# A change to a kernel

A Trainium2 kernel in Tile for eight cores. Each change is traced through the code before it is run; then its result is given, and at the end why.

## The inputs

From the reference program:

~~~python
D_MODEL = 1024
BATCH = 1
SEQ = 2048
DEPTH = 1
EXPAND = 2
D_MIX = EXPAND * D_MODEL
D_CONV = D_MIX // 2
D_LRU = D_MIX - D_CONV
N_CONV_HEADS = 8
N_LRU_HEADS = 16
LRU_HEAD_DIM = D_LRU // N_LRU_HEADS
SHORT_CONV_WIDTH = 3
LRU_CONV_WIDTH = 4
RG_LRU_C = 8.0
RMS_EPS = 1e-6
IN_COLS = 4 * D_CONV + 2 * D_LRU
kernel_name = "hymba_shortconv_rglru_hybrid"
_drawn_inputs = setup_float32
def setup_float32(seed: int = 0) -> dict:
    key = jax.random.key(0)
    ks = jax.random.split(key, 16)
    f32 = jnp.float32
    x = jax.random.normal(ks[0], (BATCH, SEQ, D_MODEL), f32)
    ln_g = 1.0 + 0.02 * jax.random.normal(ks[1], (D_MODEL,), f32)
    w_in = jax.random.normal(ks[2], (D_MODEL, IN_COLS), f32) * D_MODEL ** -0.5
    conv_w = jax.random.normal(ks[3], (SHORT_CONV_WIDTH, D_CONV), f32) * SHORT_CONV_WIDTH ** -0.5
    lru_conv_w = jax.random.normal(ks[4], (LRU_CONV_WIDTH, D_LRU), f32) * LRU_CONV_WIDTH ** -0.5
    lru_conv_b = 0.02 * jax.random.normal(ks[5], (D_LRU,), f32)
    w_a = jax.random.normal(ks[6], (N_LRU_HEADS, LRU_HEAD_DIM, LRU_HEAD_DIM), f32) * LRU_HEAD_DIM ** -0.5
    b_a = 0.02 * jax.random.normal(ks[7], (D_LRU,), f32)
    w_i = jax.random.normal(ks[8], (N_LRU_HEADS, LRU_HEAD_DIM, LRU_HEAD_DIM), f32) * LRU_HEAD_DIM ** -0.5
    b_i = 0.02 * jax.random.normal(ks[9], (D_LRU,), f32)
    a_init = jax.random.uniform(ks[10], (D_LRU,), f32, minval=0.9, maxval=0.999)
    lam = jnp.log(a_init) - jnp.log1p(-a_init)
    conv_out_g = 1.0 + 0.02 * jax.random.normal(ks[11], (D_CONV,), f32)
    lru_out_g = 1.0 + 0.02 * jax.random.normal(ks[12], (D_LRU,), f32)
    w_out = jax.random.normal(ks[13], (D_MIX, D_MODEL), f32) * D_MIX ** -0.5
    final_g = 1.0 + 0.02 * jax.random.normal(ks[14], (D_MODEL,), f32)
    return {"x": x, "ln_g": ln_g, "w_in": w_in, "conv_w": conv_w,
            "lru_conv_w": lru_conv_w, "lru_conv_b": lru_conv_b,
            "w_a": w_a, "b_a": b_a, "w_i": w_i, "b_i": b_i, "lam": lam,
            "conv_out_g": conv_out_g, "lru_out_g": lru_out_g,
            "w_out": w_out, "final_g": final_g}
def setup_float32(seed=0):
    import zlib
    import numpy as np
    out = dict(_drawn_inputs(seed))
    spreads = {}
    factors = {'ln_g': 2.87,
     'b_a': 8.0,
     'b_i': 8.0,
     'conv_out_g': 32.34,
     'lru_out_g': 32.691,
     'final_g': 8.26,
     'lru_conv_b': 3.058}
    for name, (base, spread) in spreads.items():
        noise = np.random.default_rng([zlib.crc32(name.encode()), seed]).standard_normal(out[name].shape)
        drawn = base * np.exp(spread * noise) if base else spread * noise
        out[name] = __import__('jax').numpy.asarray(drawn.astype(out[name].dtype))
    for name, factor in factors.items():
        out[name] = (out[name] * factor).astype(out[name].dtype)
    return out
def setup_inputs():
    return {k: jnp.asarray(v).astype(jnp.bfloat16) for k, v in setup_float32(0).items()}
~~~

## The kernel

This version passes the check below.

~~~python
from contextlib import ExitStack
import ml_dtypes
import numpy as np
import concourse.bass as bass
from concourse import mybir
from concourse.libnrt import PhysicalAddress, get_dma_mask_from_physical, logical_to_physical_core_id
ACT = mybir.ActivationFunctionType
ALU = mybir.AluOpType
AX = mybir.AxisListType
BF = mybir.dt.bfloat16
F32 = mybir.dt.float32
NLE = "natural_log_exp_and_others"
SILU = "silu_and_others"
ALL8 = [list(range(8))]
def input_shard_spec():
    return {"x": (None, ("core_a", "core_b", "hbm"), None)}
def constants():
    ca = np.zeros((128, 384), np.float32)
    ca[:, :128] = np.eye(128)
    ca[:, 128:256] = 1.0 / 128
    for h in range(2):
        ca[h * 64:h * 64 + 64, 256 + h * 64:320 + h * 64] = 1.0 / 64
    ct = np.zeros((8, 32), np.float32)
    for r in range(8):
        for i in range(8):
            ct[r, i] = 1.0 if (0 < i < r) else 0.0
            ct[r, 8 + i] = 0.0 if (i < r or i == 0) else 1.0
            ct[r, 16 + i] = 1.0 if i < r else 0.0
            ct[r, 24 + i] = 1.0 if i == r - 1 else 0.0
    return ca.astype(ml_dtypes.bfloat16), ct
def kernel(tc, ins, outs):
    nc = tc.nc
    pe, dve, act, pl, sp = nc.tensor, nc.vector, nc.scalar, nc.gpsimd, nc.sync
    ca, ct = constants()
    ca_d = nc.inline_tensor(ca, name="const_a")
    ct_d = nc.inline_tensor(ct, name="const_t")
    x2 = ins["x"].rearrange("b s d -> (b s) d")
    out2 = outs[0].rearrange("b s d -> (b s) d")
    w_in, w_out = ins["w_in"], ins["w_out"]
    with ExitStack() as st:
        E = mybir.EngineType
        st.enter_context(tc.manual_schedule(engines={E.PE, E.Activation, E.Pool, E.SP}))
        P = st.enter_context(tc.sbuf_pool(name="P", bufs=1))
        R = st.enter_context(tc.sbuf_pool(name="R", bufs=2))
        PS = st.enter_context(tc.psum_pool(name="PS", bufs=6))
        PG = st.enter_context(tc.psum_pool(name="PG", bufs=2))
        def T(name, shape, dt=BF, tag=None):
            return P.tile(shape, dt, name=name, tag=tag or name)
        def psum(name, dt=F32, n=512):
            return PS.tile([128, n], dt, name=name, tag="ps")
        def psg(name):
            return PG.tile([128, 512], F32, name=name, tag="pg")
        xt = [T(f"x{i}", [128, 1024]) for i in range(2)]
        cat = T("cat", [128, 384])
        lgr = T("lgr", [8, 128])
        rows = T("rows", [104, 128])
        sp.dma_start(out=xt[0][:], in_=x2[0:128, :])
        act.dma_start(out=xt[1][:], in_=x2[128:256, :])
        sp.dma_start(out=cat[:], in_=ca_d[:, :])
        act.dma_start(out=lgr[:], in_=ins["ln_g"].rearrange("(j p) -> j p", p=128))
        off = {}
        r0 = 0
        for nm, n in (("lam", 8), ("lru_conv_w", 32), ("lru_conv_b", 8), ("b_a", 8), ("b_i", 8), ("conv_w", 24),
                      ("conv_out_g", 8), ("lru_out_g", 8)):
            src = ins[nm]
            src = src.rearrange("k (j p) -> (k j) p", p=128) if len(src.shape) == 2 else src.rearrange("(j p) -> j p", p=128)
            pl.dma_start(out=rows[r0:r0 + n, :], in_=src)
            off[nm] = r0
            r0 += n
        wgc = T("wgc", [128, 4, 8, 256], tag="big0")
        wxl = T("wxl", [128, 4, 8, 256], tag="big1")
        wgl = T("wgl", [128, 4, 8, 256])
        wc1 = T("wc1", [128, 2, 8, 512])
        wcv = [[T(f"wc{q}{i}", [128, 8, 512]) for i in range(2)] if q != 1 else [wc1[:, 0], wc1[:, 1]] for q in range(3)]
        loads = []
        def after(ins, other):
            tc.add_manual_dep(ins.ins, other.ins.name,
                              mybir.DependencyInfo(mybir.DependencyClass.Sync, mybir.DependencyReason.DATA))
        def big_load(out, in_):
            ins = sp.dma_start(out=out, in_=in_)
            if len(loads) >= 3:
                after(ins, loads[-3])
            loads.append(ins)
        def wload(t, col, n):
            big_load(t, w_in[:, col:col + n].rearrange("(k p) c -> p k c", p=128))
        for p in range(4):
            wload(wgc[:, p], 3072 + 256 * p, 256)
        pid = sp.partition_id()
        tab = T("tab", [128, 32], F32)
        wload(wxl[:, 0], 4096, 256)
        sp.dma_start(out=tab[:], in_=ct_d[bass.ds(pid, 1), :].squeeze(0).partition_broadcast(128))
        wag = T("wag", [128, 8, 128])
        wig = T("wig", [128, 8, 128])
        zz = T("zz", [128, 512], tag="m1")
        dve.memset(zz[:], 0.0)
        dve.memset(wag[:].bitcast(mybir.dt.uint32), 0)
        dve.memset(wig[:].bitcast(mybir.dt.uint32), 0)
        for s in range(2):
            for w, t in (("w_a", wag), ("w_i", wig)):
                sp.dma_start(out=t[s * 64:(s + 1) * 64, :, s * 64:(s + 1) * 64],
                             in_=ins[w].rearrange("(j s) d e -> s d j e", s=2)[s])
        for p in range(1, 4):
            wload(wxl[:, p], 4096 + 256 * p, 256)
        fg = T("fg", [128, 1024])
        for i in range(2):
            for q, col in ((1, 1024), (2, 2048), (0, 0)):
                for c in range(2):
                    wload(wcv[q][i][:, :, 256 * c:256 * c + 256], col + 512 * i + 256 * c, 256)
        for p in range(4):
            wload(wgl[:, p], 5120 + 256 * p, 256)
        woa = T("woa", [128, 2, 4, 1024], tag="big0")
        wo = [woa[:, 0], woa[:, 1]] + [T(f"wo{i}", [128, 4, 1024])[:] for i in (2, 3)]
        def wo_load(i):
            for c in range(2):
                r = i * 512 + c * 256
                big_load(wo[i][:, 2 * c:2 * c + 2, :], w_out[r:r + 256, :].rearrange("(k p) d -> p k d", p=128))
        wo_load(0)
        wo_load(1)
        ident = cat[:, 0:128]
        act.preload_act_table_set(NLE)
        epst = T("epst", [128, 2], F32)
        dve.memset(epst[:, 0:1], 1e-6)
        dve.memset(epst[:, 1:2], 1e-18)
        warm = psg("warm")
        xT = T("xT", [128, 8, 260])
        ss = T("ss", [128, 8], F32)
        scr = T("scr", [128, 1024])
        xn = [T(f"xnn{i}", [128, 1024], tag=f"xn{i}") for i in range(2)]
        lng = T("lng", [128, 8], F32)
        def ln_stats(i):
            act.activation(scr[:, 0:512], xt[i][:, 0:512], ACT.Square, scale=1.0 / 32, accum_out=ss[:, 4 * i:4 * i + 1])
            dve.scalar_tensor_tensor(scr[:, 512:1024], xt[i][:, 512:1024], 1.0 / 1024, xt[i][:, 512:1024],
                                     ALU.mult, ALU.mult, accum_out=ss[:, 4 * i + 1:4 * i + 2])
            dve.tensor_scalar(ss[:, 4 * i + 1:4 * i + 2], ss[:, 4 * i + 1:4 * i + 2], 1e-6, None, ALU.add)
            act.activation(ss[:, 4 * i + 2:4 * i + 3], ss[:, 4 * i:4 * i + 1], ACT.Ln, bias=ss[:, 4 * i + 1:4 * i + 2])
            act.activation(ss[:, 4 * i + 3:4 * i + 4], ss[:, 4 * i + 2:4 * i + 3], ACT.Exp, scale=-0.5)
        tps = {}
        def ln_transpose(i):
            dve.tensor_scalar(xn[i][:], xt[i][:], ss[:, 4 * i + 3:4 * i + 4], None, ALU.mult)
            tp = tps[i] = PS.tile([128, 8, 128], BF, name="tp", tag="ps")
            for k in range(8):
                pe.transpose(tp[:, k, :], xn[i][:, k * 128:(k + 1) * 128], ident)
        def ln_evac(i):
            lo = 4 + i * 128
            tp = tps[i]
            for k0, k1 in ((0, 3), (3, 5)):
                dve.tensor_tensor(xT[:, k0:k1, lo:lo + 128], tp[:, k0:k1],
                                  lng[:, k0:k1].unsqueeze(2).to_broadcast([128, k1 - k0, 128]), ALU.mult)
            for k in (5, 6, 7):
                act.activation(xT[:, k, lo:lo + 128], tp[:, k, :], ACT.Copy, scale=lng[:, k:k + 1])
        def warm_up(n):
            for _ in range(n):
                pe.matmul(warm[:], lhsT=zz[:, 0:128], rhs=zz[:], start=True, stop=True)
        warm_up(9)
        ln_stats(0)
        pl0 = psg("pl0")
        pl0b = pl0[:].bitcast(BF)
        pe.transpose(pl0b[:, 0:8], lgr[:], ident[0:8, 0:8])
        dve.tensor_copy(lng[:], pl0b[:, 0:8])
        ln_stats(1)
        ln_transpose(0)
        warm_up(4)
        ln_transpose(1)
        warm_up(2)
        ln_evac(0)
        ln_evac(1)
        hx = T("hx", [128, 8, 4])
        dve.tensor_copy(hx[:], xT[:, :, 256:260])
        evh = T("evh", [128, 8, 32])
        with tc.collective(replica_groups=ALL8, shared_outs=[evh[:]], sems=1) as cc:
            inc = cc.remote_dma_broadcast_einops(evh[:], hx[:].rearrange("p k f -> p (k f)"), remote_sem=cc.sems[0],
                                                 repeat="R p f -> S p R f")
            cc.wait_inc(cc.sems[0], inc, acquire=[evh[:]])
        sgc = T("sgc", [128, 8, 256])
        gps = {}
        def g_mm(w, p, lo, n):
            for t in range(2):
                for k in range(8):
                    pe.matmul(gps[p][:, t * 256 + lo:t * 256 + lo + n], lhsT=w[:, p, k, t * 128:(t + 1) * 128],
                              rhs=xT[:, k, 4 + lo:4 + lo + n], start=(k == 0), stop=(k == 7))
        def g_silu(p, sg):
            act.activation(sg[:, 2 * p:2 * p + 2, :], gps[p][:].rearrange("p (t s) -> p t s", t=2), ACT.Silu)
        for p in range(2):
            gps[p] = psum("gps")
            g_mm(wgc, p, 0, 128)
        for p in range(2):
            g_mm(wgc, p, 128, 128)
        pp = psg("pp")
        ppb = pp[:].bitcast(BF)
        pe.transpose(ppb[:, 0:104], rows[:], ident[0:104, 0:104])
        prm = T("prm", [128, 104], F32)
        dve.tensor_copy(prm[:], ppb[:, 0:104])
        def pcol(nm, idx):
            return prm[:, off[nm] + idx:off[nm] + idx + 1]
        lam = prm[:, off["lam"]:off["lam"] + 8]
        ls = T("ls", [128, 8, 8], F32)
        L = lambda i: ls[:, i, :]
        s4 = T("s4", [128, 8], F32)
        hba = T("hba", [128, 16], F32)
        dve.tensor_scalar(L(7), lam, -1.0, None, ALU.mult)
        dve.tensor_tensor(L(0), lam, L(7), ALU.max)
        act.activation(L(1), L(0), ACT.Exp, scale=-1.0)
        dve.tensor_scalar(L(2), L(1), 1.0, None, ALU.add)
        act.activation(L(3), L(2), ACT.Ln)
        act.preload_act_table_set(SILU)
        dve.tensor_scalar(L(4), L(2), -1.0, None, ALU.add)
        dve.tensor_tensor(L(4), L(1), L(4), ALU.subtract)
        dve.reciprocal(L(5), L(2))
        dve.tensor_tensor(L(4), L(4), L(5), ALU.mult)
        dve.tensor_scalar(L(7), L(7), 0.0, None, ALU.max)
        dve.tensor_tensor(L(4), L(4), L(7), ALU.add)
        dve.tensor_tensor(L(3), L(3), L(4), ALU.add)
        dve.tensor_scalar(s4[:], L(3), -4.0, None, ALU.mult)
        dve.tensor_scalar(hba[:], prm[:, off["b_a"]:off["b_a"] + 16], 0.5, None, ALU.mult)
        for p in range(2):
            g_silu(p, sgc)
        for p in range(2, 4):
            gps[p] = psum("gps")
            g_mm(wgc, p, 0, 256)
            g_silu(p, sgc)
        for j in range(8):
            pl.tensor_scalar(sgc[:, j, :], sgc[:, j, :], pcol("conv_out_g", j), 0.0, ALU.mult, ALU.add)
        htmp = T("htmp", [128, 32, 8])
        dve.tensor_tensor(htmp[:], evh[:].rearrange("p r f -> p f r"),
                          tab[:, 24:32].unsqueeze(1).to_broadcast([128, 32, 8]), ALU.mult)
        with nc.allow_low_precision("one nonzero term"):
            dve.tensor_reduce(xT[:, :, 0:4], htmp[:].rearrange("p (k f) r -> p k f r", f=4), AX.X, ALU.add)
        la = T("la", [128, 8, 256], F32)
        t2 = T("t2", [128, 8, 256], F32)
        iu = T("iu", [128, 8, 256])
        rsum = T("rsum", [128, 8], F32)
        pxs, ubs = {}, {}
        def pe_x(j):
            pxs[j] = psum("px")
            for k in range(8):
                pe.matmul(pxs[j][:, 0:260], lhsT=wxl[:, j // 2, k, (j % 2) * 128:(j % 2 + 1) * 128], rhs=xT[:, k, :],
                          start=(k == 0), stop=(k == 7))
        def u_taps(j):
            px = pxs[j]
            u32 = R.tile([128, 256], F32, name="u32", bufs=3)
            act.activation(u32[:], px[:, 1:257], ACT.Identity, scale=pcol("lru_conv_w", j), bias=pcol("lru_conv_b", j))
            for k in (1, 2):
                dve.scalar_tensor_tensor(u32[:], px[:, 1 + k:257 + k], pcol("lru_conv_w", k * 8 + j), u32[:], ALU.mult, ALU.add)
            ubs[j] = R.tile([128, 256], BF, name="ub", bufs=3)
            dve.scalar_tensor_tensor(ubs[j][:], px[:, 4:260], pcol("lru_conv_w", 24 + j), u32[:], ALU.mult, ALU.add)
        def gates(j):
            pg = psg("pg")
            pe.matmul(pg[:, 0:256], lhsT=wag[:, j, :], rhs=ubs[j][:], start=True, stop=True)
            pe.matmul(pg[:, 256:512], lhsT=wig[:, j, :], rhs=ubs[j][:], start=True, stop=True)
            rt = R.tile([128, 256], F32, name="rt")
            act.activation(rt[:], pg[:, 0:256], ACT.Tanh, scale=0.5, bias=hba[:, j:j + 1], accum_out=rsum[:, j:j + 1])
            it = R.tile([128, 256], BF, name="it")
            act.activation(it[:], pg[:, 256:512], ACT.Tanh, scale=0.5, bias=hba[:, 8 + j:9 + j])
            pl.tensor_scalar(la[:, j, :], rt[:], s4[:, j:j + 1], s4[:, j:j + 1], ALU.mult, ALU.add)
            if j % 2 == 0:
                i1 = R.tile([128, 256], F32, name="i1", bufs=1)
                pl.tensor_scalar(i1[:], it[:], 1.0, 1.0, ALU.mult, ALU.add)
                pl.tensor_tensor(iu[:, j, :], i1[:], ubs[j][:], ALU.mult)
            else:
                dve.scalar_tensor_tensor(iu[:, j, :], it[:], 1.0, ubs[j][:], ALU.add, ALU.mult)
        cs = T("cs", [128, 8, 260])
        y_t = T("y_t", [128, 8, 256])
        sqc = T("sqc", [128, 8, 256], tag="sq")
        cvs, cxs, cxp = {}, {}, {}
        def proj(q, h, out, lo, n):
            for k in range(8):
                pe.matmul(out, lhsT=wcv[q][h // 4][:, k, (h % 4) * 128:(h % 4 + 1) * 128], rhs=xT[:, k, lo:lo + n],
                          start=(k == 0), stop=(k == 7))
        pcs = {}
        def pe_c(h):
            pcs[h] = psum("pc")
            proj(1, h, pcs[h][:, 0:260], 0, 260)
        def conv_c(h):
            pe_c(h)
            act.copy(cs[:, h, :], pcs[h][:, 0:260])
        def conv_x(h):
            px = psum("pxc")
            proj(2, h, px[:, 0:260], 0, 260)
            cxs[h] = R.tile([128, 260], BF, name="cx", bufs=4)
            cxp[h] = px
        def conv_cx(h):
            px = cxp[h]
            dve.tensor_tensor(cxs[h][:], cs[:, h, :], px[:, 0:260], ALU.mult)
        def taps(h, on_pool):
            if h % 2 == 0:
                cvs[h // 2] = R.tile([128, 2, 256], F32, name="cv", bufs=2)
            cv = cvs[h // 2][:, h % 2, :]
            cx = cxs[h]
            w = [pcol("conv_w", 8 * k + h) for k in range(3)]
            if on_pool:
                tmp = R.tile([128, 256], F32, name="ctmp", bufs=1)
                pl.tensor_scalar(cv, cx[:, 2:258], w[0], 0.0, ALU.mult, ALU.add)
                for k in (1, 2):
                    pl.tensor_scalar(tmp[:], cx[:, 2 + k:258 + k], w[k], 0.0, ALU.mult, ALU.add)
                    pl.tensor_tensor(cv, cv, tmp[:], ALU.add)
            else:
                act.activation(cv, cx[:, 2:258], ACT.Copy, scale=w[0])
                for k in (1, 2):
                    dve.scalar_tensor_tensor(cv, cx[:, 2 + k:258 + k], w[k], cv, ALU.mult, ALU.add)
        def conv_b(i):
            pb = psum("pb")
            for t in range(2):
                proj(0, 2 * i + t, pb[:, t * 256:(t + 1) * 256], 4, 256)
            return pb
        def conv_y(i, pb):
            s = slice(2 * i, 2 * i + 2)
            dve.tensor_tensor(y_t[:, s, :], cvs[i][:], pb[:].rearrange("p (t s) -> p t s", t=2), ALU.mult)
        def conv_sq(i):
            s = slice(2 * i, 2 * i + 2)
            act.activation(sqc[:, s, :], y_t[:, s, :], ACT.Square)
        pe_x(0)
        pe_x(1)
        u_taps(0)
        for j in range(8):
            if j < 6:
                pe_x(j + 2)
            if j < 7:
                u_taps(j + 1)
            if j % 2 == 1 and j < 7:
                conv_c(j // 2)
            if j == 6:
                conv_x(0)
                conv_c(3)
            if j == 7:
                conv_x(1)
                conv_x(2)
            gates(j)
            if j == 4:
                act.activation(t2[:, 0:4, :], la[:, 0:4, :], ACT.Tanh, scale=-1.0)
        st.enter_context(tc.manual_schedule(engines={E.DVE}))
        act.activation(t2[:, 4:8, :], la[:, 4:8, :], ACT.Tanh, scale=-1.0)
        carry = T("carry", [128, 16], F32)
        at = T("at", [128, 8], F32)
        m1 = {}
        mu = {}
        G = [slice(0, 4), slice(4, 8)]
        act.preload_act_table_set(NLE)
        def decay_a(g):
            act.activation(la[:, G[g], :], la[:, G[g], :], ACT.Exp)
        def decay_l(g):
            m1[g] = T("m1", [128, 4, 256], F32, tag=("m1", "sq")[g])
            act.activation(m1[g][:], t2[:, G[g], :], ACT.Ln, scale=0.5, bias=epst[:, 1:2])
            act.activation(t2[:, G[g], :], t2[:, G[g], :], ACT.Ln, bias=1.0)
        def decay_s(g):
            dve.tensor_tensor(m1[g][:], m1[g][:], t2[:, G[g], :], ALU.subtract)
        def decay_m(g):
            mu[g] = T("mu", [128, 4, 256], tag=("scr", "mu1")[g])
            act.activation(mu[g][:], m1[g][:], ACT.Exp, scale=0.5)
        def drive(g):
            dve.tensor_tensor(iu[:, G[g], :], mu[g][:], iu[:, G[g], :], ALU.mult)
        def scan1(j):
            dve.tensor_tensor_scan(t2[:, j, :], la[:, j, :], iu[:, j, :], 0.0, ALU.mult, ALU.add)
        def X(*hs):
            for h in hs:
                conv_x(h)
        def C(*hs):
            for h in hs:
                conv_c(h)
        def norm(i, sq, mat, z):
            sl = slice(2 * i, 2 * i + 2)
            ps = psg("pn")
            pe.matmul(ps[:], lhsT=mat, rhs=sq[:, sl, :].rearrange("p t s -> p (t s)"), start=True, stop=True)
            l1 = R.tile([128, 512], F32, name="l1", bufs=1)
            act.activation(l1[:], ps[:], ACT.Ln, bias=epst[:, 0:1])
            r1 = R.tile([128, 512], BF, name="r1", bufs=4)
            act.activation(r1[:], l1[:], ACT.Exp, scale=-0.5)
            return lambda: dve.tensor_tensor(z[:, sl, :], z[:, sl, :], r1[:].rearrange("p (t s) -> p t s", t=2), ALU.mult)
        def conv_norm(i):
            return norm(i, sqc, cat[:, 128:256], sgc)
        def gate_y(eng, i):
            sl = slice(2 * i, 2 * i + 2)
            eng.tensor_tensor(sgc[:, sl, :], sgc[:, sl, :], y_t[:, sl, :], ALU.mult)
        decay_l(0)
        conv_cx(0)
        taps(0, True)
        conv_cx(1)
        taps(1, True)
        dve.scalar_tensor_tensor(at[:], rsum[:], 256.0, s4[:], ALU.add, ALU.mult)
        conv_cx(2)
        taps(2, True)
        for h in (4, 5):
            pe_c(h)
            dve.tensor_copy(cs[:, h, :], pcs[h][:, 0:260])
        X(3)
        conv_cx(3)
        taps(3, True)
        decay_s(0)
        decay_a(0)
        decay_m(0)
        decay_l(1)
        decay_a(1)
        pb0 = conv_b(0)
        X(4, 5)
        conv_cx(4)
        taps(4, True)
        conv_cx(5)
        conv_y(0, pb0)
        drive(0)
        C(6, 7)
        scan1(0)
        scan1(1)
        scan1(2)
        decay_s(1)
        decay_m(1)
        act.activation(carry[:, 0:8], at[:], ACT.Exp)
        scan1(3)
        drive(1)
        for j in range(4, 8):
            scan1(j)
        carry_done = dve.tensor_copy(carry[:, 8:16], t2[:, :, 255:256].rearrange("p j o -> p (j o)"))
        every = T("every", [128, 8, 16], F32)
        with tc.collective(replica_groups=ALL8, shared_outs=[every[:]], sems=1) as cc:
            taps(5, True)
            inc = cc.remote_dma_broadcast_einops(every[:], carry[:], remote_sem=cc.sems[0], repeat="R p f -> S p R f")
            cc.wait_inc(cc.sems[0], inc, acquire=[every[:]])
        gate_y(pl, 0)
        del loads[:]
        loads += [carry_done] * 3
        wo_load(2)
        wo_load(3)
        sp.dma_start(out=fg[:], in_=ins["final_g"][:].partition_broadcast(128))
        conv_sq(0)
        pb1 = conv_b(1)
        X(6, 7)
        conv_y(1, pb1)
        conv_sq(1)
        conv_cx(6)
        conv_cx(7)
        gate_y(pl, 1)
        taps(6, False)
        taps(7, False)
        pb2 = conv_b(2)
        z0 = conv_norm(0)
        pb3 = conv_b(3)
        z1 = conv_norm(1)
        conv_y(3, pb3)
        conv_sq(3)
        gate_y(dve, 3)
        conv_y(2, pb2)
        conv_sq(2)
        gate_y(dve, 2)
        for k in range(8):
            w = wo[2 + k // 4][:, k % 4, :]
            pl.tensor_scalar(w, w, pcol("lru_out_g", k), 0.0, ALU.mult, ALU.add)
        z0()
        z1()
        cA = T("cA", [128, 8, 8], F32)
        cH = T("cH", [128, 8, 8], F32)
        cS = T("cS", [128, 8, 8], F32)
        ev = every[:].rearrange("p r (w j) -> p w j r", w=2)
        def tb(c):
            return tab[:, c:c + 8].unsqueeze(1).to_broadcast([128, 8, 8])
        def fl(t):
            return t[:].rearrange("p j r -> p (j r)")
        def combine():
            dve.tensor_tensor(cA[:], ev[:, 0], tb(0), ALU.mult)
            dve.tensor_tensor(cA[:], cA[:], tb(8), ALU.add)
            dve.tensor_tensor(cH[:], ev[:, 1], tb(16), ALU.mult)
            dve.tensor_tensor_scan(fl(cS), fl(cA), fl(cH), 0.0, ALU.mult, ALU.add)
        hb = T("hb", [128, 8, 256], tag="cs")
        def scan2(j):
            dve.tensor_tensor_scan(hb[:, j, :], la[:, j, :], iu[:, j, :], cS[:, j, 7:8], ALU.mult, ALU.add)
        combine()
        sgl = T("sgl", [128, 8, 256])
        zc, zl = sgc, sgl
        sql = T("sql", [128, 8, 256], tag="m1")
        gps[0] = psum("gps")
        g_mm(wgl, 0, 0, 256)
        gps[1] = psum("gps")
        g_mm(wgl, 1, 0, 256)
        z3 = conv_norm(3)
        gps[2] = psum("gps")
        g_mm(wgl, 2, 0, 256)
        z2 = conv_norm(2)
        act.preload_act_table_set(SILU)
        gps[3] = psum("gps")
        g_mm(wgl, 3, 0, 256)
        def sq_h(i):
            sl = slice(2 * i, 2 * i + 2)
            act.activation(sql[:, sl, :], hb[:, sl, :], ACT.Square)
        def gate_h(i):
            sl = slice(2 * i, 2 * i + 2)
            dve.tensor_tensor(sgl[:, sl, :], sgl[:, sl, :], hb[:, sl, :], ALU.mult)
        scan2(0)
        scan2(1)
        z3()
        z2()
        for j in range(2, 8):
            scan2(j)
        g_silu(0, sgl)
        g_silu(1, sgl)
        sq_h(0)
        g_silu(2, sgl)
        sq_h(1)
        g_silu(3, sgl)
        act.preload_act_table_set(NLE)
        sq_h(2)
        sq_h(3)
        for i in range(4):
            gate_h(i)
        scr = T("scr2", [128, 1024], tag="scr")
        ot = [T(f"ot{i}", [128, 1024], tag=f"xn{i}") for i in range(2)]
        fs = T("fs", [128, 8], F32)
        po = {}
        def po_first(i, d):
            po[i, d] = psum("po")
            if i == 1:
                pe.matmul(po[i, d][:], lhsT=ident, rhs=xt[i][:, d * 512:(d + 1) * 512], start=True, stop=False)
        def po_mm(i, d, z, half, ks):
            for k in ks:
                pe.matmul(po[i, d][:], lhsT=z[:, k, i * 128:(i + 1) * 128],
                          rhs=wo[half * 2 + k // 4][:, k % 4, d * 512:(d + 1) * 512],
                          start=(i == 0 and half == 0 and k == 0), stop=(half == 1 and k == 7))
        hres = T("hres", [128, 2, 512], F32, tag="sq")
        def fin_sq(i, d):
            sl = slice(d * 512, (d + 1) * 512)
            h = po[i, d][:]
            if i == 0:
                dve.tensor_tensor(hres[:, d, :], po[i, d][:], xt[i][:, sl], ALU.add)
                h = hres[:, d, :]
            act.activation(scr[:, sl], h, ACT.Square, scale=1.0 / 32, accum_out=fs[:, 4 * i + d:4 * i + d + 1])
            return h
        def fin_out(i, hs):
            b = 4 * i
            act.activation(fs[:, b + 2:b + 3], fs[:, b + 1:b + 2], ACT.Ln, bias=fs[:, b:b + 1])
            act.activation(fs[:, b + 3:b + 4], fs[:, b + 2:b + 3], ACT.Exp, scale=-0.5)
            act.activation(scr[:, 0:512], hs[0], ACT.Copy, scale=fs[:, b + 3:b + 4])
            dve.scalar_tensor_tensor(ot[i][:, 512:1024], hs[1], fs[:, b + 3:b + 4], fg[:, 512:1024], ALU.mult, ALU.mult)
            dve.tensor_tensor(ot[i][:, 0:512], scr[:, 0:512], fg[:, 0:512], ALU.mult)
        def half0(i, d):
            po_first(i, d)
            po_mm(i, d, zc, 0, range(8))
        def last(i):
            hs = []
            for d in range(2):
                po_mm(i, d, zl, 1, range(8))
                hs.append(fin_sq(i, d))
                if d == 0:
                    dve.tensor_scalar(fs[:, 4 * i:4 * i + 1], fs[:, 4 * i:4 * i + 1], 1e-6, None, ALU.add)
            fin_out(i, hs)
        def lru_norm(i):
            return norm(i, sql, cat[:, 256:384], sgl)
        def lru_norm(i):
            return norm(i, sql, cat[:, 256:384], sgl)
        half0(0, 0)
        lru_norm(0)()
        lru_norm(1)()
        half0(0, 1)
        lru_norm(2)()
        half0(1, 0)
        lru_norm(3)()
        last(0)
        half0(1, 1)
        last(1)
        fin = [T(f"fin{i}", [128, 8, 1024], tag=("big1", "wc1")[i]) for i in range(2)]
        groups = [(0, (1, 4)), (0, (2, 5)), (0, (6, 3, 7))] + [(1, (r,)) for r in (1, 4, 2, 5, 6, 3, 7)]
        def sem_of(i, r):
            return [n for n, (gi, rs) in enumerate(groups) if gi == i and r in rs][0]
        with tc.collective(replica_groups=ALL8, shared_outs=[fin[0][:], fin[1][:]], sems=len(groups)) as cc:
            for arm in tc.SwitchCoreId([mybir.EngineType.Pool], n=128):
                rank = arm.logical % 8
                root = logical_to_physical_core_id(arm.logical - rank, arm.node_id_4, trn_type="TRN2")
                mask = get_dma_mask_from_physical(arm.pa.phys, root)
                dst = PhysicalAddress.from_phys(root, node_id=arm.node_id_4)
                for i in range(2):
                    if rank != 0:
                        cc.remote_dma(fin[i][:, rank, :], ot[i][:], remote_sem=cc.sems[sem_of(i, rank)], pid=dst.pnc,
                                      routing_id=dst.rid, dma_engine_mask=mask)
                if rank == 0:
                    cc.wait_entry_barrier(synchronizes=[fin[0][:], fin[1][:]])
                    for i, rs in groups:
                        cc.wait_inc(cc.sems[sem_of(i, rs[0])], sum(16 if r < 4 else 8 for r in rs),
                                    acquire=[fin[i][:, r, :] for r in rs])
        o4 = out2.rearrange("(r i p) d -> i p r d", r=8, i=2)
        with tc.If(pid == 0):
            for n, (i, rs) in enumerate(groups):
                if n in (0, 3):
                    sp.dma_start(out=o4[i][:, 0], in_=ot[i][:])
                for r in rs:
                    sp.dma_start(out=o4[i][:, r], in_=fin[i][:, r, :])
~~~

## The check

Each version is built for the chip and then run in the instruction-level simulator with its race detector on. The run must end, and the outputs must be finite and agree with the reference within bounds. A version can fail by a data race, a semaphore race, a deadlock, NaN or inf, wrong values, a read of memory that it has not written, or a refusal by the build. The simulator fills memory that was never written with NaN and refuses most reads of bytes that still belong to an earlier tile. Tile gives a tile its slot at its first write; tiles of one tag take their slots in the order in which the code first writes them, while other ready work may be reordered; a deadlock over slots is found when the kernel is built.

## Change 1, to the kernel above

~~~diff
--- before.py
+++ after.py
@@ -101,13 +101,13 @@
                              in_=ins[w].rearrange("(j s) d e -> s d j e", s=2)[s])
         for p in range(1, 4):
             wload(wxl[:, p], 4096 + 256 * p, 256)
+            wload(wgl[:, p - 1], 5120 + 256 * (p - 1), 256)
+        wload(wgl[:, 3], 5120 + 256 * 3, 256)
         fg = T("fg", [128, 1024])
         for i in range(2):
             for q, col in ((1, 1024), (2, 2048), (0, 0)):
                 for c in range(2):
                     wload(wcv[q][i][:, :, 256 * c:256 * c + 256], col + 512 * i + 256 * c, 256)
-        for p in range(4):
-            wload(wgl[:, p], 5120 + 256 * p, 256)
         woa = T("woa", [128, 2, 4, 1024], tag="big0")
         wo = [woa[:, 0], woa[:, 1]] + [T(f"wo{i}", [128, 4, 1024])[:] for i in (2, 3)]
         def wo_load(i):
@@ -276,14 +276,14 @@
         def conv_x(h):
             px = psum("pxc")
             proj(2, h, px[:, 0:260], 0, 260)
-            cxs[h] = R.tile([128, 260], BF, name="cx", bufs=4)
+            cxs[h] = R.tile([128, 260], BF, name="cx", bufs=5)
             cxp[h] = px
         def conv_cx(h):
             px = cxp[h]
             dve.tensor_tensor(cxs[h][:], cs[:, h, :], px[:, 0:260], ALU.mult)
         def taps(h, on_pool):
             if h % 2 == 0:
-                cvs[h // 2] = R.tile([128, 2, 256], F32, name="cv", bufs=2)
+                cvs[h // 2] = R.tile([128, 2, 256], F32, name="cv", bufs=3)
             cv = cvs[h // 2][:, h % 2, :]
             cx = cxs[h]
             w = [pcol("conv_w", 8 * k + h) for k in range(3)]
@@ -308,27 +308,38 @@
         def conv_sq(i):
             s = slice(2 * i, 2 * i + 2)
             act.activation(sqc[:, s, :], y_t[:, s, :], ACT.Square)
+        sgl = T("sgl", [128, 8, 256])
+        def g_unit(n):
+            p, t = divmod(n, 2)
+            if t == 0:
+                gps[p] = psum("gpl")
+            for k in range(8):
+                pe.matmul(gps[p][:, t * 256:t * 256 + 256], lhsT=wgl[:, p, k, t * 128:(t + 1) * 128],
+                          rhs=xT[:, k, 4:260], start=(k == 0), stop=(k == 7))
+            if t == 1:
+                g_silu(p, sgl)
+                for j in (2 * p, 2 * p + 1):
+                    pl.tensor_scalar(sgl[:, j, :], sgl[:, j, :], pcol("lru_out_g", j), 0.0, ALU.mult, ALU.add)
         pe_x(0)
         pe_x(1)
         u_taps(0)
+        units = {1: (0,), 2: (1,), 3: (2,), 4: (3,), 5: (4,), 6: (5, 6), 7: (7,)}
         for j in range(8):
             if j < 6:
                 pe_x(j + 2)
             if j < 7:
                 u_taps(j + 1)
-            if j % 2 == 1 and j < 7:
-                conv_c(j // 2)
-            if j == 6:
-                conv_x(0)
-                conv_c(3)
+            for n in units.get(j, ()):
+                g_unit(n)
             if j == 7:
-                conv_x(1)
-                conv_x(2)
+                pe_c(0)
             gates(j)
             if j == 4:
                 act.activation(t2[:, 0:4, :], la[:, 0:4, :], ACT.Tanh, scale=-1.0)
+            if j == 6:
+                act.activation(t2[:, 4:6, :], la[:, 4:6, :], ACT.Tanh, scale=-1.0)
         st.enter_context(tc.manual_schedule(engines={E.DVE}))
-        act.activation(t2[:, 4:8, :], la[:, 4:8, :], ACT.Tanh, scale=-1.0)
+        act.activation(t2[:, 6:8, :], la[:, 6:8, :], ACT.Tanh, scale=-1.0)
         carry = T("carry", [128, 16], F32)
         at = T("at", [128, 8], F32)
         m1 = {}
@@ -370,80 +381,83 @@
         def gate_y(eng, i):
             sl = slice(2 * i, 2 * i + 2)
             eng.tensor_tensor(sgc[:, sl, :], sgc[:, sl, :], y_t[:, sl, :], ALU.mult)
+        def CX(h):
+            if h:
+                pe_c(h)
+            conv_x(h)
+        def cs_copy(eng, h):
+            (eng.tensor_copy if eng is dve else eng.copy)(cs[:, h, :], pcs[h][:, 0:260])
         decay_l(0)
+        dve.scalar_tensor_tensor(at[:], rsum[:], 256.0, s4[:], ALU.add, ALU.mult)
+        CX(0)
+        cs_copy(dve, 0)
         conv_cx(0)
         taps(0, True)
+        CX(1)
+        cs_copy(dve, 1)
         conv_cx(1)
         taps(1, True)
-        dve.scalar_tensor_tensor(at[:], rsum[:], 256.0, s4[:], ALU.add, ALU.mult)
+        decay_l(1)
+        decay_s(0)
+        CX(2)
+        cs_copy(dve, 2)
         conv_cx(2)
         taps(2, True)
-        for h in (4, 5):
-            pe_c(h)
-            dve.tensor_copy(cs[:, h, :], pcs[h][:, 0:260])
-        X(3)
+        decay_s(1)
+        decay_m(0)
+        decay_a(0)
+        drive(0)
+        decay_m(1)
+        CX(3)
+        cs_copy(dve, 3)
         conv_cx(3)
         taps(3, True)
-        decay_s(0)
-        decay_a(0)
-        decay_m(0)
-        decay_l(1)
-        decay_a(1)
-        pb0 = conv_b(0)
-        X(4, 5)
-        conv_cx(4)
-        taps(4, True)
-        conv_cx(5)
-        conv_y(0, pb0)
-        drive(0)
-        C(6, 7)
         scan1(0)
         scan1(1)
+        decay_a(1)
+        act.activation(carry[:, 0:8], at[:], ACT.Exp)
         scan1(2)
-        decay_s(1)
-        decay_m(1)
-        act.activation(carry[:, 0:8], at[:], ACT.Exp)
         scan1(3)
         drive(1)
-        for j in range(4, 8):
-            scan1(j)
+        CX(4)
+        cs_copy(act, 4)
+        conv_cx(4)
+        scan1(4)
+        scan1(5)
+        CX(5)
+        cs_copy(act, 5)
+        scan1(6)
+        scan1(7)
         carry_done = dve.tensor_copy(carry[:, 8:16], t2[:, :, 255:256].rearrange("p j o -> p (j o)"))
+        conv_cx(5)
         every = T("every", [128, 8, 16], F32)
         with tc.collective(replica_groups=ALL8, shared_outs=[every[:]], sems=1) as cc:
-            taps(5, True)
+            taps(4, True)
             inc = cc.remote_dma_broadcast_einops(every[:], carry[:], remote_sem=cc.sems[0], repeat="R p f -> S p R f")
             cc.wait_inc(cc.sems[0], inc, acquire=[every[:]])
-        gate_y(pl, 0)
         del loads[:]
         loads += [carry_done] * 3
         wo_load(2)
         wo_load(3)
         sp.dma_start(out=fg[:], in_=ins["final_g"][:].partition_broadcast(128))
+        pb0 = conv_b(0)
+        CX(6)
+        cs_copy(act, 6)
+        taps(5, False)
+        conv_y(0, pb0)
+        gate_y(pl, 0)
         conv_sq(0)
+        CX(7)
+        cs_copy(act, 7)
+        conv_cx(6)
+        taps(6, False)
+        conv_cx(7)
         pb1 = conv_b(1)
-        X(6, 7)
+        taps(7, False)
         conv_y(1, pb1)
+        gate_y(pl, 1)
         conv_sq(1)
-        conv_cx(6)
-        conv_cx(7)
-        gate_y(pl, 1)
-        taps(6, False)
-        taps(7, False)
-        pb2 = conv_b(2)
         z0 = conv_norm(0)
-        pb3 = conv_b(3)
-        z1 = conv_norm(1)
-        conv_y(3, pb3)
-        conv_sq(3)
-        gate_y(dve, 3)
-        conv_y(2, pb2)
-        conv_sq(2)
-        gate_y(dve, 2)
-        for k in range(8):
-            w = wo[2 + k // 4][:, k % 4, :]
-            pl.tensor_scalar(w, w, pcol("lru_out_g", k), 0.0, ALU.mult, ALU.add)
-        z0()
-        z1()
         cA = T("cA", [128, 8, 8], F32)
         cH = T("cH", [128, 8, 8], F32)
         cS = T("cS", [128, 8, 8], F32)
@@ -458,46 +472,37 @@
             dve.tensor_tensor(cH[:], ev[:, 1], tb(16), ALU.mult)
             dve.tensor_tensor_scan(fl(cS), fl(cA), fl(cH), 0.0, ALU.mult, ALU.add)
         hb = T("hb", [128, 8, 256], tag="cs")
+        zc, zl = sgc, sgl
+        sql = T("sql", [128, 8, 256], tag="m1")
         def scan2(j):
             dve.tensor_tensor_scan(hb[:, j, :], la[:, j, :], iu[:, j, :], cS[:, j, 7:8], ALU.mult, ALU.add)
-        combine()
-        sgl = T("sgl", [128, 8, 256])
-        zc, zl = sgc, sgl
-        sql = T("sql", [128, 8, 256], tag="m1")
-        gps[0] = psum("gps")
-        g_mm(wgl, 0, 0, 256)
-        gps[1] = psum("gps")
-        g_mm(wgl, 1, 0, 256)
-        z3 = conv_norm(3)
-        gps[2] = psum("gps")
-        g_mm(wgl, 2, 0, 256)
-        z2 = conv_norm(2)
-        act.preload_act_table_set(SILU)
-        gps[3] = psum("gps")
-        g_mm(wgl, 3, 0, 256)
         def sq_h(i):
             sl = slice(2 * i, 2 * i + 2)
             act.activation(sql[:, sl, :], hb[:, sl, :], ACT.Square)
-        def gate_h(i):
+        def gate_h(eng, i):
             sl = slice(2 * i, 2 * i + 2)
-            dve.tensor_tensor(sgl[:, sl, :], sgl[:, sl, :], hb[:, sl, :], ALU.mult)
+            eng.tensor_tensor(sgl[:, sl, :], sgl[:, sl, :], hb[:, sl, :], ALU.mult)
+        combine()
+        pb2 = conv_b(2)
+        z1 = conv_norm(1)
+        z0()
         scan2(0)
         scan2(1)
-        z3()
-        z2()
-        for j in range(2, 8):
-            scan2(j)
-        g_silu(0, sgl)
-        g_silu(1, sgl)
         sq_h(0)
-        g_silu(2, sgl)
+        gate_h(pl, 0)
+        conv_y(2, pb2)
+        conv_sq(2)
+        gate_y(pl, 2)
+        pb3 = conv_b(3)
+        z2 = conv_norm(2)
+        z1()
+        scan2(2)
+        scan2(3)
         sq_h(1)
-        g_silu(3, sgl)
-        act.preload_act_table_set(NLE)
-        sq_h(2)
-        sq_h(3)
-        for i in range(4):
-            gate_h(i)
+        gate_h(pl, 1)
+        conv_y(3, pb3)
+        conv_sq(3)
+        gate_y(dve, 3)
         scr = T("scr2", [128, 1024], tag="scr")
         ot = [T(f"ot{i}", [128, 1024], tag=f"xn{i}") for i in range(2)]
         fs = T("fs", [128, 8], F32)
@@ -527,9 +532,6 @@
             act.activation(scr[:, 0:512], hs[0], ACT.Copy, scale=fs[:, b + 3:b + 4])
             dve.scalar_tensor_tensor(ot[i][:, 512:1024], hs[1], fs[:, b + 3:b + 4], fg[:, 512:1024], ALU.mult, ALU.mult)
             dve.tensor_tensor(ot[i][:, 0:512], scr[:, 0:512], fg[:, 0:512], ALU.mult)
-        def half0(i, d):
-            po_first(i, d)
-            po_mm(i, d, zc, 0, range(8))
         def last(i):
             hs = []
             for d in range(2):
@@ -542,18 +544,38 @@
             return norm(i, sql, cat[:, 256:384], sgl)
         def lru_norm(i):
             return norm(i, sql, cat[:, 256:384], sgl)
-        half0(0, 0)
-        lru_norm(0)()
+        po_first(0, 0)
+        po_mm(0, 0, zc, 0, range(4))
+        z2()
+        scan2(4)
+        scan2(5)
+        gate_h(dve, 2)
+        sq_h(2)
+        po_mm(0, 0, zc, 0, range(4, 6))
+        z3 = conv_norm(3)
+        po_first(0, 1)
+        po_mm(0, 1, zc, 0, range(6))
+        l0 = lru_norm(0)
+        z3()
+        scan2(6)
+        scan2(7)
+        gate_h(dve, 3)
+        sq_h(3)
+        l0()
+        for d in range(2):
+            po_mm(0, d, zc, 0, (6, 7))
         lru_norm(1)()
-        half0(0, 1)
+        po_first(1, 0)
+        po_mm(1, 0, zc, 0, range(4))
         lru_norm(2)()
-        half0(1, 0)
+        po_mm(1, 0, zc, 0, range(4, 8))
         lru_norm(3)()
         last(0)
-        half0(1, 1)
+        po_first(1, 1)
+        po_mm(1, 1, zc, 0, range(8))
         last(1)
         fin = [T(f"fin{i}", [128, 8, 1024], tag=("big1", "wc1")[i]) for i in range(2)]
-        groups = [(0, (1, 4)), (0, (2, 5)), (0, (6, 3, 7))] + [(1, (r,)) for r in (1, 4, 2, 5, 6, 3, 7)]
+        groups = [(i, (r,)) for i in range(2) for r in (1, 3, 5, 4, 7, 2, 6)]
         def sem_of(i, r):
             return [n for n, (gi, rs) in enumerate(groups) if gi == i and r in rs][0]
         with tc.collective(replica_groups=ALL8, shared_outs=[fin[0][:], fin[1][:]], sems=len(groups)) as cc:
@@ -574,7 +596,7 @@
         o4 = out2.rearrange("(r i p) d -> i p r d", r=8, i=2)
         with tc.If(pid == 0):
             for n, (i, rs) in enumerate(groups):
-                if n in (0, 3):
+                if n in (0, 7):
                     sp.dma_start(out=o4[i][:, 0], in_=ot[i][:])
                 for r in rs:
                     sp.dma_start(out=o4[i][:, r], in_=fin[i][:, r, :])
~~~

### Trace

1. The hunks in order.
   - `wgl` loads move ahead of the `wcv` loads (tile `wgl`, the `loads` chain).
   - `cx` goes from 4 to 5 buffers, `cv` from 2 to 3.
   - `sgl` is declared earlier; `g_unit` fills it inside the gate loop (tag "ps", ACT Silu, Pool scale by `lru_out_g`). `conv_c`/`conv_x` leave the loop and `pe_c(0)` enters; the second Tanh over `la` is split 4:6 and 6:8.
   - The middle is reordered around `CX` and `cs_copy`, `taps(4, True)` sits in the collective, and the Pool scaling of `wo` goes.
   - The `wgl` block and two table preloads go; `gate_h` takes an engine; `scan2`, `sq_h`, norms and gates interleave.
   - `half0` is replaced by split `po_mm` calls.
   - `groups` becomes 14 single-rank entries; the local output moves to n in (0, 7).

2. `wgl` loads. For p = 1, 2, 3 the calls write `wgl[:, 0]`, `[:, 1]`, `[:, 2]`, then `wgl[:, 3]`, from columns 5120, 5376, 5632, 5888. That is every quarter once. `wgl` has its own tag, and each load depends only on an earlier `loads[-3]`. Nothing on SP now waits on something traced later than before; `wo_load(0)` still follows all of them.

3. Space, as both rings grow. Bytes per partition.
   - Inputs and weights: x 4096, cat 768, lgr and rows 512, big0, big1, `wgl` and `wc1` 65536, four other `wcv` tiles 32768, tab 128, wag and wig 4096, m1 4096, fg 2048, wo2 and wo3 16384. Sum 130432.
   - Then epst 32 (padded), xT 4160, ss 32, scr 2048, xn 4096, lng 32, hx 64, evh 512, sgc 4096, prm 416, ls 256, s4 32, hba 64, htmp 512, la and t2 16384, iu 4096, rsum 32. Running sum 167296.
   - Then cs 4160, y_t 4096, sq 4096, carry and at with padding 96, mu1 2048, every 512, cA/cH/cS 768, sgl 4096, fs 32. Running sum 187200.
   - Pool R: u32 3072, ub 1536, rt 2048, it 1024, i1 1024, cx 5 x 544 = 2720, cv 3 x 2048 = 6144, ctmp 1024, l1 2048, r1 4096. Sum 24736.
   - Total 211936. The Trainium skill gives 224 KiB less a 16 KiB descriptor scratch, about 208 KiB. It fits with about 900 bytes left; anything the builder places unseen would have to stay under that.

4. `g_unit`. Units run as j=1: 0, j=2: 1, j=3: 2, j=4: 3, j=5: 4, j=6: 5 and 6, j=7: 7, so each (p, t) occurs once and t=0 allocates before t=1. Does the second half's `start=(k == 0)` spoil the first half in the same bank? The skill says `first_mm` clears bits, not data; columns 0:256 are already a finished sum, so nothing accumulates there again. `g_silu(p, sgl)` reads after t=1. No hazard.

5. Table set. `act.preload_act_table_set(SILU)` precedes the gates, and the only later `preload_act_table_set(NLE)` stands after the last Tanh, `t2[:, 6:8, :]`. All Silu calls are now before it. After it only Ln, Exp, Square, Copy and copies remain, so both removed preloads have no user left.

6. The split Tanh. At j=6 it reads `la[:, 4:6]`, written by Pool in gates(4) and gates(5). The rest reads 6:8 after gates(7). `decay_a`, which overwrites `la`, follows both. Coverage is 0:4, 4:6, 6:8. Complete.

7. "ps" slots (6). In the loop at most px(j+1), px(j+2) and one `gpl` are live; for instance at j=3 px5 and `gpl1` after `u_taps(4)`. At j=7, after unit 7, only `pc0`. `CX(0)` skips `pe_c` since h is 0, and uses `pcs[0]` from the loop. Each later CX adds two and they are consumed nearby; the worst place is pxc6, pc7 and pxc7 around `CX(7)`, as `conv_y(0, pb0)` has released pb0. At the end there are four `po` tiles. Never above 6. Each "pg" tile is read by the Ln right after its matmul, so two banks suffice.

8. `cv` and `cx` rings. `taps(4, True)` opens `cvs[2]` while `cvs[0]` and `cvs[1]` are unread by `conv_y`: three live, three buffers. `cvs[3]` opens in `taps(6, False)`, after `conv_y(0, pb0)`. For `cx`, `conv_cx(5)` is the sixth write and needs cx0, whose reader `taps(0, True)` is earlier on Pool. `conv_cx(6)` needs cx1, also consumed. Would two `cv` buffers have been a cycle? That is exactly what the third avoids.

9. Shared tags. "sq": `m1[1]` is written in `decay_l(1)` and last read in `decay_m(1)`; `sqc` first appears in `conv_sq(0)`, later; `hres` comes in `last(0)`, after `conv_norm(3)` read `sqc`. "m1": `sql` starts at `sq_h(0)`, long after `decay_m(0)`. "cs": `hb` starts at `scan2(0)`, after `conv_cx(7)`. "scr": `mu[0]` ends at `drive(0)`, before `scr2`. All in order.

10. Decay and scan. DVE runs `decay_s(0)`, `decay_s(1)`, `drive(0)`, scan1(0) to scan1(3), `drive(1)`, scan1(4) to scan1(7). ACT runs both `decay_l`, then `decay_m(0)`, `decay_a(0)`, `decay_m(1)`, `decay_a(1)`, the carry Exp. `scan1(0)` overwrites `t2[:, 0]` only after `decay_s(0)` read it, and `la` is already exponentiated. `scan1(4)` follows `decay_a(1)` and `drive(1)`. `at` is computed after all `rsum` columns. Values match the old ones, and the engine orders form no loop.

11. Moving `lru_out_g`. Previously row block k of `wo[2 + k // 4]` was multiplied; now `sgl[:, j]` with the same `pcol("lru_out_g", j)`, and channel j*128+p multiplies that weight row. The norm is taken of `hb` alone, so the product is the same up to rounding. Was Pool also the ordering between the `wo` load and the matmuls? The matmuls now read `wo[2]` straight from the DMA, an access Tile tracks. The Pool operands are all SBUF with an F32 scalar, legal.

12. Conv gate and norms. `conv_sq(i)` precedes `conv_norm(i)` for each i: 0 and 1 before z0 and z1, 2 before z2, 3 before z3. Gates on `sgc` precede the matching `z*()`. `po_mm(0, 0, zc, 0, range(4))` needs z0 and z1, both called; range(4, 6) follows `z2()`; (6, 7) follows `z3()`. At most two r1 tiles wait at once, of four.

13. Accumulation in `po`. For i=0, `start` is true only for k=0 of half 0, in the first range of each d. For i=1, `po_first` starts with the residual. `stop` comes at half 1, k=7. Each k from 0 to 7 occurs once: d=0 has 0-3, 4-5, 6-7; d=1 has 0-5, 6-7; (1,0) has 0-3, 4-7. No term is lost or doubled.

14. LRU side. `sq_h(i)` and `gate_h` follow scan2(2i) and scan2(2i+1) for every i; `combine()` precedes scan2 and follows the wait on `every`. `l0()` and the other norm products all precede `last(0)`. A Pool gate followed by a DVE multiply on the same `sgl` slice is an ordinary tracked dependency.

15. Gather. Fourteen groups, `sems=len(groups)` = 14, `sem_of` unique per (i, r). Each wait is 16 for r < 4 or 8 otherwise, the same contribution the old sums used (1 and 4 gave 24). No semaphore has two senders now. n=0 gives i=0 and n=7 gives i=1, so both local blocks are stored once; all fourteen remote blocks follow. The 14 are few beside the 256 the skill lists. `fin[1]` on "wc1" starts after the last `pe_c(7)`, with the entry barrier kept.

16. Weighing. No step leads to a failure. The riskiest access is `taps(4, True)` opening a third `cv` tile before any `conv_y`, closed by `name="cv", bufs=3`. The residual doubt is the margin of step 3, about 900 bytes. The forecast is a pass.

Verdict before the run: it passes the check (chance of passing: 84 in 100).

### Result

The version passed the check.

## Why change 1 passed

A near version deadlocked:

~~~text
concourse.bass_interp.DeadlockException: Deadlock detected!
Tile cv_872 (needed by I-874, InstTensorScalarPtr from kernel.py::292) is waiting for a slot of tag 'cv' (without tag= or offset=, a tile's tag is its name) of pool 'R' (bufs=2); all of that tag's slots are held by cv_715, cv_774.
If the tiles on a line above must be live at the same time, raise bufs= for their tag or give some of them another tag.
Core 0, ins I-875, InstTensorScalarPtr from kernel.py::294 deadlocked waiting for instruction I-874, InstTensorScalarPtr from kernel.py::292 to start in instruction I-875
[cut]
~~~

From that version to this one:

~~~diff
--- before.py
+++ after.py
@@ -277,5 +277,5 @@
             px = psum("pxc")
             proj(2, h, px[:, 0:260], 0, 260)
-            cxs[h] = R.tile([128, 260], BF, name="cx", bufs=4)
+            cxs[h] = R.tile([128, 260], BF, name="cx", bufs=5)
             cxp[h] = px
         def conv_cx(h):
@@ -284,5 +284,5 @@
         def taps(h, on_pool):
             if h % 2 == 0:
-                cvs[h // 2] = R.tile([128, 2, 256], F32, name="cv", bufs=2)
+                cvs[h // 2] = R.tile([128, 2, 256], F32, name="cv", bufs=3)
             cv = cvs[h // 2][:, h % 2, :]
             cx = cxs[h]
~~~

The tightest place is the `cv` ring. `taps` opens a tile on every even `h`, and a slot comes free only after `conv_y(i, pb)` has read `cvs[i]`. In the changed order `taps(0, True)`, `taps(2, True)` and `taps(4, True)` all precede the first `conv_y`: `conv_y(0, pb0)` stands after the collective. Three tiles are therefore live, and `name="cv", bufs=3` gives each one a slot.

The near version has `bufs=2`. Its message names the third tile, cv_872, waiting while cv_715 and cv_774 hold both slots, and I-875 waiting behind I-874. Pool is in manual order. The message is cut before the rest of the cycle, but the printed code gives it: `taps(5, False)` stands ahead of `conv_y(0, pb0)` on DVE, also in manual order, and its ACT and DVE writes go into `cvs[2]`, the tile that still waits for a slot. The read of `cvs[0]` that would free a slot therefore cannot start. The deciding rule, from the message and the stated slot behaviour, is that a tile's first write needs a free slot of its tag.

The near version also has `cx` at 4. No run separates that from `cv`; the message names only `cv`. The kernel before the change also opened `cvs[2]` in `taps(4, True)` ahead of `conv_y(0, pb0)`, yet two `cv` slots were enough: only `conv_cx(5)` stood between them on DVE, and `taps(5, True)` came later and on Pool. Nothing ahead of `conv_y(0, pb0)` on DVE needed `cvs[2]`, so Pool's wait for the slot was only a delay.

On a chip. No chip run of this version is shown, and a pass in the simulator leaves that open.

The trace in hindsight. The forecast was right. Step 8 decided it: three live `cv` tiles, three buffers. Its closing remark, "exactly what the third avoids", is correct but was a guess: the step never traced `taps(5, False)` ahead of `conv_y(0, pb0)` on DVE, which makes two buffers a cycle rather than a delay.

Step 7 is false in "px(j+1), px(j+2) and one `gpl` are live": at j=6 units 5 and 6 run together, so `gps[3]` can open before the Silu of `gps[2]` has read it, two in all, still within six. Its sentence that each "pg" tile is read by the Ln right after its matmul is also false for the tiles of `gates(j)`, which two Tanh activations read; these too are read right after their matmuls, so the conclusion stands.

Step 3's sum recounts to 211936, margin about 900; its doubt about unseen builder space is settled for this build by the pass.

To carry over. When a reader that frees a ring slot is moved later, check every instruction ahead of it on its manually ordered engine for one that needs the tile still waiting for that slot; if there is one, the order is a cycle, which another buffer for the ring, another tag for some of its tiles, or a place behind the reader for that instruction can break.
